# A change to a kernel

A Trainium2 kernel in raw Bass. Each change is traced through the code before it is run; then its result is given, and at the end why.

## The inputs

From the reference program:

~~~python
D_MODEL = 1024
BATCH = 1
SEQ = 1024
DEPTH = 1
DEC_BATCH = 1
DEC_SEQ = 64
PAST_LEN = 512
CHUNK = 64
D_MIX = D_MODEL
RW_WIDTH = D_MIX // 2
RW_HD = 64
RW_HEADS = RW_WIDTH // RW_HD
RW_W_RANK = 64
RW_A_RANK = 64
RW_G_RANK = 128
RW_COLS = 3 * RW_WIDTH + RW_W_RANK + RW_A_RANK + RW_G_RANK
RW_GN_EPS = 64e-5
DA_WIDTH = D_MIX - RW_WIDTH
DA_HEADS = 4
DA_HD = 64
DA_VD = 2 * DA_HD
DA_COLS = 3 * DA_WIDTH
DA_SCALE = 1.0 / math.sqrt(DA_HD)
ROT_DIM = DA_HD // 4
ROPE_THETA = 500000.0
Q_BLOCK = 128
IN_COLS = RW_COLS + DA_COLS
PEER_HEADS = 8
PEER_NKEYS = 128
PEER_N = PEER_NKEYS * PEER_NKEYS
PEER_DK = 256
PEER_HALF = PEER_DK // 2
PEER_TOPK = 16
PEER_BLOCK = 128
LN_EPS = 1e-5
ALPHA = (2.0 * DEPTH) ** 0.25
BETA = (8.0 * DEPTH) ** -0.25
kernel_name = 'hymba_rwkv7_diffattn_peer_stream_step'
~~~

The reference program's inputs, by name, type and shape:

~~~text
x_prompt: float32 [1, 1024, 1024]
x_sample: float32 [1, 64, 1024]
cache_k: float32 [1, 1, 512, 4, 128]
cache_v: float32 [1, 1, 512, 4, 128]
state_wkv: float32 [1, 1, 8, 64, 64]
state_shift: float32 [1, 1, 1, 1792]
ln_in_g: float32 [1024]
ln_in_b: float32 [1024]
w_in: float32 [1, 1024, 3328]
shift_mu: float32 [1, 1792]
rw_w0: float32 [1, 512]
rw_w2: float32 [1, 64, 512]
rw_a0: float32 [1, 512]
rw_a2: float32 [1, 64, 512]
rw_g2: float32 [1, 128, 512]
rw_kk: float32 [1, 512]
rw_ka: float32 [1, 512]
rw_rk: float32 [1, 8, 64]
rw_lnx_g: float32 [1, 512]
rw_lnx_b: float32 [1, 512]
da_lq1: float32 [1, 64]
da_lk1: float32 [1, 64]
da_lq2: float32 [1, 64]
da_lk2: float32 [1, 64]
da_subln_g: float32 [1, 128]
w_out: float32 [1, 1024, 1024]
ln1_g: float32 [1, 1024]
ln1_b: float32 [1, 1024]
peer_wq: float32 [1, 1024, 2048]
peer_subkeys: float32 [1, 8, 2, 128, 128]
peer_u: float32 [1, 16384, 1024]
peer_v: float32 [1, 16384, 1024]
ln2_g: float32 [1, 1024]
ln2_b: float32 [1, 1024]
~~~

## The kernel

This version passes the check below. Parts that the changes do not touch are left out, as marked.

~~~python
from contextlib import ExitStack
import math
import numpy as np
import concourse.bass as bass
from concourse import mybir
F32 = mybir.dt.float32
I32 = mybir.dt.int32
BF16 = mybir.dt.bfloat16
U32 = mybir.dt.uint32
ALU = mybir.AluOpType
ACT = mybir.ActivationFunctionType
AX = mybir.AxisListType
P = 128
D = 1024
KT = D // P
SEQ, DEC, PAST = 1024, 64, 512
CH = 64
HD = 64
RW = 512
NJ = RW // P
RW_COLS = 1792
DA = 512
ROT = 16
THETA = 500000.0
# ... lines 25 to 31 left out
SEG = 256
NCH = SEG // CH
NT = SEG // P
PIECE = 4
U_ROWS = 8
V_ROWS = 11
BESIDE = 20
QUAD = 32
EIGHTH = 8
MU, W0, A0, KKW, KAW, RKW, LXG, LXB, SHIFT, SUBG, LNG, LNB = 0, 14, 18, 22, 26, 30, 34, 38, 42, 56, 57, 65
NPAR = 73
# ... lines 43 to 48 left out
        self.n, self.sample, self.start, self.width = n, sample, start, width
        self.rows = min(width, P)
        self.tiles = (width + P - 1) // P
        self.chunks = width // CH
        self.last = sample or start + width == SEQ
# ... lines 54 to 59 left out
def main_steps(s):
    steps = [("embed", s, 0)]
# ... lines 62 to 126 left out
def cuts(kind, s, j):
# ... lines 128 to 135 left out
    if kind == "attn":
        steps = [("qkv", 4 / s.tiles, 0.5 / s.tiles)] * s.tiles + [("rope", 1, 1.5)]
# ... lines 138 to 176 left out
def ring_homes():
# ... lines 178 to 180 left out
    last, homes = [None] * (V_ROWS + U_ROWS), []
# ... lines 182 to 185 left out
        last[place] = n
# ... lines 187 to 203 left out
class Tally:
    def __init__(self, eng, own):
        self.eng, self.own, self.seen, self.made = eng, own, {}, 0
    def next(self, sem, n=1):
        self.seen[sem.name] = self.seen.get(sem.name, 0) + n
        self.eng.wait_ge(sem, self.seen[sem.name])
# ... lines 210 to 213 left out
    def link(self, ins):
        self.made += 1
        ins.then_inc(self.own, 1)
        self.eng.wait_ge(self.own, self.made)
    def told(self, ins, sem):
        ins.then_inc(sem, 1)
        self.next(sem)
def build(nc, ins, outs):
# ... lines 222 to 224 left out
    with ctx:
# ... lines 226 to 232 left out
        def part(*shape):
# ... lines 234 to 239 left out
        ident = part(P)
        eye2 = part(HD)
        ones2 = part(P)
        mean2 = part(P)
# ... lines 244 to 249 left out
        par = part(NPAR)
# ... lines 251 to 253 left out
        eps_gn = sb("eps_gn", [P, 1])
# ... lines 255 to 263 left out
        hT = sb("hT", [P, KT, SEG])
# ... lines 265 to 286 left out
        def carve(*shape):
            n = int(np.prod(shape))
            a = arena[:, top[0]:top[0] + n]
            top[0] += n
            assert top[0] <= ARENA, top[0]
            if len(shape) == 1:
                return a
            names = "abcd"[:len(shape)]
            kw = {c: v for c, v in zip(names[1:], shape[1:])}
            return a.rearrange(f"p ({' '.join(names)}) -> p {' '.join(names)}", **kw)
# ... lines 297 to 303 left out
        raw2 = carve(2, SEG + 1)
        dif = carve(SEG)
        top[0] = 3000
        x_in = carve(NT, D)
        top[0] = 0
        raw = carve(3, SEG + 1)
        delta = carve(SEG)
        lw = carve(SEG)
        cum = carve(SEG)
        a_t = carve(SEG)
        dec_n = carve(SEG)
        kk = carve(SEG)
        early_end = top[0] = max(top[0], 5 * SEG + 2 * NCH * CH + 3 * NCH * CH + SEG)
# ... lines 317 to 320 left out
        tok = carve(3, NCH, CH)
        yraw = carve(SEG)
        assert top[0] <= early_end
        top[0] = early_end
        rkv = carve(3, SEG)
# ... lines 326 to 333 stand in the diff
        bonus = carve(SEG)
        lt_ab = carve(NCH, 2, CH)
        mk_ak = carve(NCH, 2, CH)
        xt = carve(NCH, CH)
        p1s, us, s_out = (rkk[:, i * HD:(i + 1) * HD] for i in range(3))
        keysT = carve(SEQ)
        vals = carve(KT, P)
        qT = carve(SEG)
        qk = carve(NT, 2 * P)
        o_sq = carve(P)
        probs = carve(2, SEQ)
        by_cos, by_sin = (probs[:, 0, 512 * i:512 * i + NT * 4 * ROT].rearrange("p (g d) -> p g d", d=ROT) for i in range(2))
# ... lines 346 to 350 left out
        ss = carve(NT)
        rms = carve(NT)
# ... lines 353 to 356 left out
        qsT = carve(2, SEG)
# ... lines 358 to 360 left out
        scores = carve(NT, 2 * PH, NK)
        v16 = carve(NT, 2 * PH, TOPK)
# ... lines 363 to 366 left out
        t16 = carve(NT, PH, TOPK)
# ... lines 368 to 375 left out
        i16 = carve(NT, 2 * PH, TOPK).bitcast(U32)
        pos = carve(NT, PH, TOPK).bitcast(U32)
        posb = carve(4, PH * TOPK).bitcast(U32)
        skT = carve(2 * PH, NK)
        idx_f = carve(NT, SLOTS)
        top[0] = 9600
        lam_work = carve(HD)
        lam_in = carve(4, HD)
        pm = ctx.enter_context(nc.psum_tensor("pm", [P, 6, 512], F32))
        pacc = ctx.enter_context(nc.psum_tensor("pacc", [P, 2, 512], F32))
# ... lines 386 to 392 stand in the diff
            oT_full oT_read rms_ready h1_twin wset m_read q_full q_read qs_full qs_read idx_ready
            shift_full shift_read shift_stored idx_turned folded idx_t_ready u_used v_summed gelu_done
            weight_ready weight_turned spread_ready f_read mv2s sd2s y_ready y_stored lnm_in
            max_exp exp_ready topk_done""".split()
        S = {n: sem(n) for n in names}
# ... lines 398 to 400 left out
        PER_SEG_MAIN = 2 + NJ
        def enter(eng, me, kind, s, j):
            place = {"embed": 0, "rwkv": 1 + j, "attn": 1, "project": 1 + NJ}[kind]
            attn = NJ * s.n + {"embed": 0, "rwkv": 0, "attn": j, "project": NJ}[kind]
# ... lines 405 to 409 left out
        def leave(eng, me, chain="main"):
            eng.drain().then_inc(S[("abar_" if chain == "attn" else "bar_") + me], 1)
# ... lines 412 to 438 left out
        def sl(s, t):
            return slice(t * P, t * P + s.rows)
        def cols(s, c):
            return slice(c * CH, c * CH + CH)
        def halves():
            return (slice(0, HD), slice(HD, P))
        def x_rows(s, t):
            src = ins["x_sample"] if s.sample else ins["x_prompt"]
            return src[0, s.start + t * P:s.start + t * P + s.rows, :]
        RAW = ((1, 0), (2, 2), (0, 1))
        def column(k, x):
            return wts[:, k % 2, :, x * P:(x + 1) * P]
# ... lines 451 to 456 left out
        SETS = []
# ... lines 458 to 462 left out
        HOME = {x: i for i, x in enumerate(SETS[:2 * NJ + 1 + 9])}
        def set_number(kind, s, j, i=0):
            return s.n * (2 * NJ + 1) + 9 * pass_number(s, i if kind in ("out", "q") else 0) + HOME[kind, j]
        def weights_in(k):
            return 16 * (k // 2 + 1)
        @block.sync
        def _(sp):
            tl = Tally(sp, None)
            loaded = [0]
            def load_set(k):
                if k < len(SETS):
                    n = set_width(*SETS[k])
                    src = ins["sets"][HOME[SETS[k]], :, 0:KT * n].rearrange("p (k n) -> p k n", n=n)
                    sp.dma_start(wts[:, k % 2, :, 0:n], src).then_inc(S[f"w{k % 2}"], 16)
# ... lines 477 to 484 left out
            for kind, s, j in sp_steps:
                out_k, out_v = (k_s, v_s) if s.sample else (k_p, v_p)
                if kind == "embed":
# ... lines 488 to 490 left out
                    for t in range(s.tiles):
                        sp.dma_start(x_in[0:s.rows, t, :], x_rows(s, t)).then_inc(S[f"x_in{t}"], 16)
                        if t == 0:
                            if s.n == 0:
                                sp.dma_start(block_in[:, :], ins["block"]).then_inc(S["const_in"], 16)
                                sp.dma_start(lam_in[:, :, :], ins["lams"].rearrange("p (a b) -> p a b", b=HD)).then_inc(S["const_in"], 16)
                    if s.n == 0:
# ... lines 498 to 503 left out
                        sp.dma_start(state[:, 1, :, :], ins["state"].rearrange("p (j v) -> p j v", j=NJ)).then_inc(S["late_in"], 16)
# ... lines 505 to 522 left out
                elif kind == "attn":
# ... lines 524 to 539 left out
                    if not s.sample:
                        sp.dma_start(kt_d[j, :, s.past:s.past + s.width], keysT[:, s.past:s.past + s.width]).then_inc(S["kt_stored"], 16)
# ... lines 542 to 623 left out
        def _(act):
# ... lines 625 to 629 left out
            def spread_block(g, b):
# ... lines 631 to 636 left out
                src = wgt_t[:, 0:quads * QUAD].rearrange("p (a b) -> p a b", b=QUAD)[:, :, b * EIGHTH:(b + 1) * EIGHTH]
                act.activation(diagonal(n % 2, quads, b), src, ACT.Copy).then_inc(S["spread_ready"], 1)
# ... lines 639 to 645 left out
            def extra(kind, g):
# ... lines 647 to 652 left out
                elif kind == "close":
# ... lines 654 to 656 left out
                    if g > 0:
                        rows = TILES[g - 1][0].rows
                        tl.next(S["mv2s"])
                        act.activation(sd2[0:rows, :], mv2[0:rows, 1:2], ACT.Sqrt, bias=eps_ln[0:rows, :]).then_inc(S["sd2s"], 1)
# ... lines 661 to 671 left out
            def mixing(steps):
                for kind, s, j in steps:
                    if kind == "embed":
                        enter(act, "act", kind, s, j)
                        for t in range(s.tiles):
                            tl.next(S["mv"])
                            act.activation(sd1[0:s.rows], mv1[0:s.rows, 1:2], ACT.Sqrt, bias=eps_ln[0:s.rows, :]).then_inc(S["sd"], 1)
                            for i in range(2):
# ... lines 680 to 682 left out
                                for k in range(4 * i, 4 * i + 4):
                                    x = act.activation(hT[:, k, sl(s, t)], pm[:, i, k % 4 * P:k % 4 * P + s.rows], ACT.Identity,
                                                       bias=par[:, LNB + k:LNB + k + 1], scale=par[:, LNG + k:LNG + k + 1])
                                x.then_inc(S["t_read"], 1)
                            yield "tile"
                        if s.n == 0:
                            act.wait_ge(S["const_in"], 32)
                            act.activation(prev[:, 1, :], par[:, SHIFT:SHIFT + 14], ACT.Copy)
# ... lines 691 to 695 left out
                        for x in range(2):
                            copy_row(raw2[:, x, :], pm[:, 2 + x, 0:s.width], s, 12 + x, "lora_full").then_inc(S["lora_read"], 1)
                        yield "lora"
                        tl.next(S["lora_mixed"])
                        act.activation(wl_al[0:64, 0:s.width], wl_al[0:64, 0:s.width], ACT.Tanh)
                        act.activation(gate_in[:, 0:s.width], gate_in[:, 0:s.width], ACT.Sigmoid)
                        leave(act, "act")
                        yield "end"
                    elif kind == "rwkv":
                        w = s.width
                        for x, bank in RAW:
                            copy_row(raw[:, x, :], pm[:, bank, 0:w], s, 4 * x + j, "raw_full").then_inc(S["raw_read"], 1)
                        enter(act, "act", kind, s, j)
                        tl.next(S["lo_full"])
                        act.activation(lw[:, 0:w], pm[:, 0, 0:w], ACT.Sigmoid, bias=par[:, W0 + j:W0 + j + 1]).then_inc(S["lo_sig"], 1)
                        tl.next(S["lo_full"])
                        act.activation(a_t[:, 0:w], pm[:, 2, 0:w], ACT.Sigmoid, bias=par[:, A0 + j:A0 + j + 1]).then_inc(S["lo_sig"], 1)
                        tl.next(S["lo_full"])
                        act.activation(g_t[:, 0:w], pm[:, 1, 0:w], ACT.Copy).then_inc(S["lo_sig"], 1)
# ... lines 715 to 721 stand in the diff
                        yield "decay"
                        yield "grams"
                        tl.next(S["tok_full"])
                        act.activation(tok[:, 0:2, 0:s.chunks, :],
                                       pm[:, 1, :].rearrange("p (x c n) -> p x c n", x=2, c=NCH)[:, :, 0:s.chunks, :],
                                       ACT.Copy).then_inc(S["tok_read"], 1)
                        tl.next(S["tok_full"])
                        act.activation(tok[:, 2, 0:s.chunks, :], pm[:, 2, 0:w].rearrange("p (c n) -> p c n", n=CH),
                                       ACT.Copy).then_inc(S["tok_read"], 1)
                    elif kind == "levels":
                        for l in range(1, 6):
                            tl.next(S["z_full"])
                            act.activation(zs[:, 0:s.chunks, :], pm[:, 1, 0:s.width].rearrange("p (c n) -> p c n", n=CH),
                                           ACT.Copy).then_inc(S["z_read"], 1)
                            if l < 5:
                                tl.next(S["xm_full"])
                                act.activation(xm[:, 0:s.chunks, :], pm[:, 2, 0:s.width].rearrange("p (c n) -> p c n", n=CH),
                                               ACT.Copy).then_inc(S["x_ready"], 1)
                            tl.next(S["xz_full"])
                            act.activation(xt[:, 0:s.chunks, :], pm[:, 0, 0:s.width].rearrange("p (c n) -> p c n", n=CH),
                                           ACT.Copy).then_inc(S["xt_ready"], 1)
                            yield "level"
                    elif kind == "chunks":
                        w = s.width
                        st = state[:, 1 if s.sample else 0, j, :]
                        for c in range(s.chunks):
                            tl.next(S["p1_full"])
                            act.activation(p1s, pm[:, 0, 0:HD], ACT.Copy).then_inc(S["p1_read"], 1)
                            yield "p1"
                            tl.next(S["u_full"])
                            act.activation(us, pm[:, 1, 0:HD], ACT.Copy).then_inc(S["u_read"], 1)
                            yield "u"
                            tl.next(S["s_full"])
                            act.activation(st, pm[:, 2, 0:HD], ACT.Copy, scale=dec_i[:, c, CH:CH + 1]).then_inc(S["st_new"], 1)
                            if c == s.chunks - 1:
                                tl.next(S["y_full"])
                                act.activation(yraw[:, 0:w], pm[:, 0, SEG:SEG + w], ACT.Copy).then_inc(S["y_read"], 1)
# ... lines 759 to 765 stand in the diff
                        leave(act, "act")
                        yield "variance"
                        yield "end"
                    elif kind == "attn":
# ... lines 770 to 776 left out
                        for t in range(s.tiles):
                            tl.next(S["qkT_full"])
                            bank = 5 - 2 * t
                            act.activation(qT[:, sl(s, t)], pm[:, bank, 0:s.rows], ACT.Copy, scale=DA_SCALE).then_inc(S["qkT_read"], 1)
                            act.activation(keysT[:, s.past + t * P:s.past + t * P + s.rows], pm[:, bank, P:P + s.rows],
                                           ACT.Copy).then_inc(S["qkT_read"], 1)
                        yield "rope"
                        for t in range(s.tiles):
                            r, nk = s.rows, s.past + t * P + s.rows
                            for which in maps(s, t):
                                yield "scores"
                                tl.next(S["max_ready"])
                                for c in which:
                                    x = act.activation(probs[0:r, c, 0:nk], score_map(s, t, c), ACT.Exp, bias=negm[0:r, c:c + 1],
# ... lines 791 to 794 left out
                            for b in range((nb + 3) // 4):
                                bank = 5 - 2 * b
# ... lines 797 to 811 left out
                        act.activation(rms[0:r, 0:s.tiles], ss[0:r, 0:s.tiles], ACT.Sqrt, bias=eps_ln[0:r, :], scale=1.0 / P).then_inc(S["rms_ready"], 1)
                        yield "scale"
                        tl.next(S["oT_full"])
                        act.activation(mixT[:, NJ + j, 0:s.width], pm[:, 4, P:P + s.width], ACT.Copy, scale=sub_scale[:, :]).then_inc(S["oT_read"], 1)
# ... lines 816 to 823 left out
                    elif kind == "norm":
                        for t in s.passes[j]:
                            tl.next(S["mv"])
                            act.activation(sd3[0:s.rows], mv3[0:s.rows, 1:2], ACT.Sqrt, bias=eps_ln[0:s.rows, :]).then_inc(S["sd"], 1)
# ... lines 828 to 853 left out
                    elif kind == "topk":
# ... lines 855 to 864 left out
                        if j == s.tiles - 1:
                            leave(act, "act")
            interleave({c: mixing(STEPS[c]) for c in STEPS}, u_part, v_part, extra)
        @block.tensor
        def _(pe):
# ... lines 870 to 873 left out
            def dense(out, lhs, rhs, more=False):
                for k in range(KT):
                    x = pe.matmul(out, lhs(k), rhs(k), start=(k == 0), stop=(k == KT - 1 and not more))
                return x
            def transpose_tile(s, t, src, bank, later):
                for i in range(2):
                    if later:
                        tl.next(S["t_read"])
                    for k in range(4):
                        x = pe.transpose(pm[:, bank + i, k * P:k * P + s.rows], src[0:s.rows, (4 * i + k) * P:(4 * i + k + 1) * P],
                                         ident[0:s.rows, 0:s.rows])
                    x.then_inc(S["t_full"], 1)
            def per_head(bank, col, width, lhs, rhs, start=True, stop=True):
# ... lines 887 to 892 stand in the diff
            def u_part(g, q, part):
                pass
            def v_part(g, q, c):
                n = pieces_before(g) + q
                b, left = divmod(q, block_pieces(g))
# ... lines 898 to 900 left out
                for k in range(PIECE):
# ... lines 902 to 907 left out
                    x = pe.matmul(pacc[out, c, :], spread_w[:, blocks % 2, quad, place % EIGHTH, :], row[:, c * 512:(c + 1) * 512],
                                  start=(place == 0), stop=(place == QUAD - 1), skip_group_check=True)
                    if c == 1:
                        x.then_inc(S["v_summed"], 1)
            def extra(kind, g):
                if kind == "open" and g > 0:
                    rows = TILES[g - 1][0].rows
                    if g > 1:
                        pe.wait_ge(S["f_read"], g - 1)
                    pe.wait_ge(S["weight_ready"], g)
                    if folds(g - 1) == 1:
                        x = pe.transpose(pacc[:, 0, 0:rows], wgt[0:rows, :], ident[0:rows, 0:rows])
                    else:
# ... lines 921 to 930 stand in the diff
                        enter(pe, "pe", kind, s, j)
                        k0 = set_number("embed", s, 0)
                        for t in range(s.tiles):
                            tl.next(S["h_ready"])
                            transpose_tile(s, t, x_in[:, t, :], 0, t > 0)
                            yield "tile"
                        if s.n > 0:
                            old = SEGMENTS[s.n - 1]
                            for t in range(old.tiles):
                                pe.wait_ge(S["idx_ready"], old.first_tile + t + 1)
                                x = pe.transpose(pm[:, 5, t * P:t * P + old.rows], idx_f[0:old.rows, t, :], ident[0:old.rows, 0:old.rows])
                            x.then_inc(S["idx_turned"], old.tiles)
                        tl.next(S["t_read"], 2)
                        pe.wait_ge(S[f"w{k0 % 2}"], weights_in(k0))
                        for x in range(2):
                            dense(pm[:, 2 + x, 0:s.width], lambda k: column(k0, x)[:, k, :], lambda k: hT[:, k, 0:s.width]
                                  ).then_inc(S["lora_full"], 1)
                        leave(pe, "pe")
                        yield "lora"
                        yield "end"
                    elif kind == "rwkv":
                        w = s.width
                        if j == 0:
# ... lines 954 to 956 left out
                            for x, bank in RAW:
                                raw_row(s, j, x, bank)
                        enter(pe, "pe", kind, s, j)
                        c = slice(j * P, (j + 1) * P)
                        for bank, m, x in ((0, lora_wa[0:64, c], wl_al[0:64, 0:w]), (2, lora_wa[64:128, c], wl_al[64:128, 0:w]),
                                           (1, lora_g[:, c], gate_in[:, 0:w])):
                            tl.next(S["raw_read"])
                            pe.matmul(pm[:, bank, 0:w], m, x, start=True, stop=True).then_inc(S["lo_full"], 1)
# ... lines 965 to 975 stand in the diff
                        for c in range(s.chunks):
                            x = per_head(2, c * P, P, kt[:, cols(s, c)], kr[:, c].rearrange("p a t -> p (a t)"))
                        x.then_inc(S["g_full"], 1)
                        for c in range(s.chunks):
                            per_head(0, c * CH, CH, kr[:, c, 0, :], bt[:, cols(s, c)])
                        pe.matmul(pm[:, 0, SEG:SEG + w], ones2[:, :], rkk[:, 0:w], start=True, stop=True).then_inc(S["g_full"], 1)
                        yield "grams"
                        tl.next(S["g_read"])
                        for n, src in enumerate((kt, bt)):
                            for c in range(s.chunks):
                                for h in halves():
                                    x = pe.matmul(pm[h, 1, n * SEG + c * CH:n * SEG + (c + 1) * CH], src[h, cols(s, c)], ident[h, h],
                                                  start=True, stop=True, skip_group_check=True)
                        x.then_inc(S["tok_full"], 1)
                        tl.next(S["g_read"])
                        for c in range(s.chunks):
                            for h in halves():
                                x = pe.matmul(pm[h, 2, cols(s, c)], rkv[h, 2, cols(s, c)], ident[h, h],
                                              start=True, stop=True, skip_group_check=True)
                        x.then_inc(S["tok_full"], 1)
                        tl.next(S["join_ready"])
                        tl.next(S["tok_read"], 2)
                    elif kind == "levels":
                        for l in range(1, 6):
                            w = s.width
                            tl.next(S["x_first" if l == 1 else "x_ready"])
                            for c in range(s.chunks):
                                x = per_head(1, c * CH, CH, joins[:, l - 1, c, :], xm[:, c, :])
                            x.then_inc(S["z_full"], 1)
# ... lines 1005 to 1017 left out
                    elif kind == "chunks":
                        st = state[:, 1 if s.sample else 0, j, :]
                        tl.next(S["xt_ready"])
                        for c in range(s.chunks):
                            if c > 0:
                                tl.next(S["st_new"])
                            per_head(0, 0, HD, kr[:, c, 0, :], st, True, False)
                            per_head(0, 0, HD, mk_ak[:, c, 0, :], tok[:, 2, c, :], False, True).then_inc(S["p1_full"], 1)
                            yield "p1"
                            tl.next(S["p1_read"])
                            per_head(1, 0, HD, xt[:, c, :], p1s).then_inc(S["u_full"], 1)
                            pe.matmul(pm[:, 2, 0:HD], ident[:, :], st, start=True, stop=False, skip_group_check=True)
                            per_head(2, 0, HD, tok[:, 0, c, :], tok[:, 2, c, :], False, False)
                            per_head(0, SEG + c * CH, CH, st, kr[:, c, 1, :], True, False)
                            per_head(0, SEG + c * CH, CH, tok[:, 2, c, :], mk_ak[:, c, 1, :], False, False)
                            yield "u"
                            tl.next(S["u_read"])
                            per_head(2, 0, HD, tok[:, 1, c, :], us, False, True).then_inc(S["s_full"], 1)
                            x = per_head(0, SEG + c * CH, CH, us, lt_ab[:, c, 1, :], False, True)
# ... lines 1037 to 1040 left out
                        w = s.width
                        tl.next(S["y_read"])
                        pe.matmul(pm[:, 2, 0:w], mean2[:, :], yraw[:, 0:w], start=True, stop=True).then_inc(S["mean_full"], 1)
                        if s.last:
                            for h in halves():
                                x = pe.matmul(pm[h, 0, 0:HD], st[h], ident[h, h], start=True, stop=True)
                            x.then_inc(S["out_full"], 1)
                        elif j + 1 < NJ:
# ... lines 1049 to 1065 stand in the diff
                    elif kind == "attn":
                        enter(pe, "pe", kind, s, j)
                        k0 = set_number("attn", s, j)
                        pe.wait_ge(S[f"w{k0 % 2}"], weights_in(k0))
                        for t in range(s.tiles):
                            dense(pm[0:s.rows, 3 + t, 0:3 * P], lambda k: hT[:, k, sl(s, t)],
                                  lambda k: wts[:, k0 % 2, k, :]).then_inc(S["qkv_full"], 1)
                            yield "qkv"
                        for t in range(s.tiles):
                            tl.next(S["roped"])
                            for n in range(2):
                                x = pe.transpose(pm[:, 5 - 2 * t, n * P:n * P + s.rows], qk[0:s.rows, t, n * P:(n + 1) * P],
                                                 ident[0:s.rows, 0:s.rows])
# ... lines 1079 to 1083 left out
                        for t in range(s.tiles):
# ... lines 1085 to 1087 left out
                            for which in maps(s, t):
                                if which == (1,):
                                    tl.next(S["half_ready"])
                                for c in which:
                                    hc = halves()[c]
                                    for n in range(0, nk, 512):
                                        m = min(512, nk - n)
                                        bank = 3 + (c if len(which) > 1 else n // 512)
# ... lines 1096 to 1122 left out
                    elif kind == "project":
                        if j == 0:
                            enter(pe, "pe", kind, s, j)
                        for i in range(3):
                            k0 = set_number("out", s, i, j)
                            pe.wait_ge(S[f"w{k0 % 2}"], weights_in(k0))
# ... lines 1129 to 1142 left out
                    elif kind == "query":
                        def query(c):
                            k0 = set_number("q", s, c // 3, j)
                            if c % 3 == 0:
                                pe.wait_ge(S[f"w{k0 % 2}"], weights_in(k0))
                            dense(pm[:, c % 2, own], lambda k: column(k0, c % 3)[:, k, :], lambda k: hT[:, k, own]).then_inc(S["q_full"], 1)
# ... lines 1149 to 1165 left out
                        if s.last:
                            pe.transpose(pm[0:14, 4, 0:P], prev[:, 1 if s.sample else 0, :], ident[:, :]).then_inc(S["shift_full"], 1)
                    elif kind == "topk":
# ... lines 1169 to 1171 left out
                        if s.sample:
# ... lines 1173 to 1175 left out
                            for f, h in enumerate(halves()):
                                pe.matmul(pm[h, 4, 0:n], ident[0:s.rows, 0:s.rows], idx_f[0:s.rows, j, f * n:(f + 1) * n], start=True, stop=True,
                                          skip_group_check=True)
# ... lines 1179 to 1187 left out
        def _(v):
# ... lines 1189 to 1210 left out
            def layer_norm(x, stats, mv, sd, r, gain, said, dev, ready, src=None, landed=False):
                src = x if src is None else src
# ... lines 1213 to 1241 left out
            def extra(kind, g):
# ... lines 1243 to 1246 left out
                elif kind == "close":
# ... lines 1248 to 1252 left out
                    if g < len(TILES):
# ... lines 1254 to 1258 left out
                        v.tensor_tensor(wgt[:, 0:n], dots[:, 0:n], gates[:, seg.n % 2, t, 0:n], ALU.mult).then_inc(S["weight_ready"], 1)
# ... lines 1260 to 1262 left out
            def mixing(steps):
                for kind, s, j in steps:
                    if kind == "embed":
                        enter(v, "dve", kind, s, j)
                        for t in range(s.tiles):
# ... lines 1268 to 1270 left out
                            tl.told(v.tensor_scalar(x, x, mv1[0:s.rows, 0:1], sd1[0:s.rows], ALU.subtract, ALU.mult), S["h_ready"])
# ... lines 1272 to 1275 left out
                        for x, dst in enumerate((wl_al, gate_in)):
                            tl.next(S["lora_read"])
                            shift(dst[:, 0:s.width], raw2[:, x, :], s.width, par[:, MU + 12 + x:MU + 13 + x], dif)
                        v.drain().then_inc(S["lora_mixed"], 1)
                        leave(v, "dve")
                        yield "end"
                    elif kind == "rwkv":
                        enter(v, "dve", kind, s, j)
                        w = s.width
# ... lines 1285 to 1290 left out
                        for x, bank in RAW:
                            tl.next(S["raw_read"])
                            c = 4 * x + j
                            shift(rkv[:, x, 0:w], raw[:, x, :], w, par[:, MU + c:MU + c + 1], delta)
                            if x == 1:
                                tl.link(v.tensor_scalar(kk[:, 0:w], K, par[:, KKW + j:KKW + j + 1], None, ALU.mult))
                                tl.told(v.tensor_tensor(sq[:, 0:w], kk[:, 0:w], kk[:, 0:w], ALU.mult), S["sq_ready"])
                        yield "shifted"
# ... lines 1299 to 1313 stand in the diff
                        tl.link(v.tensor_tensor(kr[:, 0:s.chunks, 1, :], chunked(R), dec_i[:, 0:s.chunks, 1:CH + 1], ALU.mult))
                        tl.link(v.tensor_tensor(kt[:, 0:w], K, dec_n[:, 0:w], ALU.mult))
                        tl.told(v.tensor_tensor(bt[:, 0:w], sq[:, 0:w], dec_n[:, 0:w], ALU.mult), S["kr_ready"])
                        n = s.chunks
                        def gram(bank, width):
                            return pm[:, bank, 0:n * width].rearrange("p (c t) -> p c t", t=width)
                        mask = causal[:, :, :].rearrange("p a t -> p (a t)")[:, None, :].to_broadcast([P, n, P])
                        yield "grams"
                        tl.next(S["g_full"])
                        tl.told(v.tensor_tensor(lt_ab[:, 0:n].rearrange("p c a t -> p c (a t)"), gram(1, P), mask, ALU.mult), S["g_read"])
                        tl.next(S["g_full"])
                        tl.told(v.tensor_tensor(mk_ak[:, 0:n].rearrange("p c a t -> p c (a t)"), gram(2, P), mask, ALU.mult), S["g_read"])
                        tl.next(S["g_full"])
                        eye = eye2[:, None, :].to_broadcast([P, n, CH])
                        tl.link(v.tensor_tensor(xm[:, 0:n, :], gram(0, CH), first_lo[:, None, :].to_broadcast([P, n, CH]), ALU.mult))
                        tl.link(v.tensor_tensor(xm[:, 0:n, :], xm[:, 0:n, :], eye, ALU.add))
                        tl.link(v.tensor_tensor(xt[:, 0:n, :], lt_ab[:, 0:n, 0, :], lower[:, 0, None, :].to_broadcast([P, n, CH]), ALU.mult))
                        tl.told(v.tensor_tensor(xt[:, 0:n, :], xt[:, 0:n, :], eye, ALU.add), S["x_first"])
                        tl.told(v.tensor_tensor(joins[:, :, 0:n, :], lt_ab[:, None, 0:n, 0, :].to_broadcast([P, 5, n, CH]),
                                                lower[:, 1:6, None, :].to_broadcast([P, 5, n, CH]), ALU.mult), S["join_ready"])
                        tl.told(v.tensor_tensor(bonus[:, 0:w], pm[:, 0, SEG:SEG + w], V, ALU.mult), S["bon_read"])
# ... lines 1335 to 1337 left out
                    elif kind == "chunks":
                        w = s.width
                        for c in range(s.chunks):
                            yield "p1"
                            yield "u"
                            yield "state"
                        yield "mean"
                        tl.next(S["mean_full"])
                        tl.link(v.tensor_tensor(yraw[:, 0:w], yraw[:, 0:w], pm[:, 2, 0:w], ALU.subtract))
# ... lines 1347 to 1354 stand in the diff
                        yield "end"
                    elif kind == "attn":
                        enter(v, "dve", kind, s, j)
                        for t in range(s.tiles):
                            yield "qkv"
                        r = s.rows
                        for t in range(s.tiles):
                            tl.next(S["qkv_read"])
                            x = qk[0:r, t, :].rearrange("p (g d) -> p g d", d=HD)[:, :, 0:ROT].rearrange("p g (a d) -> p g a d", a=2)
                            for i, out in enumerate((by_cos, by_sin)):
                                factor = rope[0:r, s.first_tile + t, None, None, 8 * i:8 * i + 8].to_broadcast([r, 4, 2, 8])
                                tl.link(v.tensor_tensor(out[0:r, 4 * t:4 * t + 4, :].rearrange("p g (a d) -> p g a d", a=2), x, factor, ALU.mult))
                        x, g = qk[0:r, 0:s.tiles, :].rearrange("p t (g d) -> p (t g) d", d=HD), slice(0, 4 * s.tiles)
# ... lines 1368 to 1482 left out
def rope_tables():
    half = ROT // 2
    pos = np.concatenate([np.arange(SEQ), PAST + np.arange(DEC)]).astype(np.float32)
    inv = np.power(np.float32(THETA), -np.arange(half, dtype=np.float32) * np.float32(2.0 / ROT)).astype(np.float32)
    ang = pos[:, None] * inv[None, :]
    both = np.concatenate([np.cos(ang), np.sin(ang)], 1).astype(np.float32)
# ... lines 1489 to 1519 left out
def kernel(**inputs):
# ... lines 1521 to 1524 left out
    for name in _INS:
        arrays[f"in_{name}"] = np.ascontiguousarray(inputs[name])
        ins[name] = nc.dram_tensor(f"in_{name}", arrays[f"in_{name}"].shape, F32, kind="ExternalInput").ap()
# ... lines 1528 to 1534 left out
    for name, x in laid.items():
        arrays[f"in_{name}"] = np.ascontiguousarray(x, dtype=np.float32)
        ins[name] = nc.dram_tensor(f"in_{name}", arrays[f"in_{name}"].shape, F32, kind="ExternalInput").ap()
# ... lines 1538 to 1541 left out
~~~

## The check

Each version is built for the chip and then run in the instruction-level simulator with its race detector on. The run must end, and the outputs must be finite and agree with the reference within bounds. A version can fail by a data race, a semaphore race, a deadlock, NaN or inf, wrong values, a read of memory that it has not written, or a refusal by the build. The simulator fills memory that was never written with NaN and refuses most reads of bytes that still belong to an earlier tile.

## Change 1, to the kernel above

~~~diff
--- before.py
+++ after.py
@@ -326,8 +326,9 @@
         g_t = carve(SEG)
         dec_i = carve(NCH, CH + 1)
         sq = carve(SEG)
-        nrm = carve(SEG)
         rkk = carve(SEG)
+        inv_k = carve(2 * NT)
+        inv_y = carve(2 * NT)
         kr = carve(NCH, 2, CH)
         kt = carve(SEG)
         bt = carve(SEG)
@@ -386,7 +387,7 @@
         names = """own_dve own_act own_pool own_pe bar_sp bar_act bar_pe bar_dve abar_sp abar_act abar_pe abar_dve sk_in keys_found g_read bon_read half_ready const_in late_in consts
             lam_ready lam_exp_ready x_in0 x_in1 w0 w1 mv sd h_ready t_full t_read
             lora_full lora_read lora_mixed raw_full raw_read lo_full lo_sig cum_ready exps sq_ready n2_full
-            nrm_ready kr_ready g_full masked tok_full tok_read join_ready x_ready z_full z_read
+            nrm_ready inv_k_ready inv_k_full inv_y_ready inv_y_full inv_y_read kr_ready g_full masked tok_full tok_read join_ready x_ready z_full z_read
             xz_full x_first xt_ready xm_full p1_full p1_read u_full u_read s_full st_new y_full y_read mean_full ysq_ready var_full
             ysd out_full out_read st_stored hist qkv_full qkv_read roped kv_stored qkT_full
             qkT_read kt_stored sc_full max_ready prob_ready att_ready attT_full attT_read o_full o_read o_ready
@@ -715,7 +716,7 @@
                         yield "raw"
                         yield "shifted"
                         tl.next(S["n2_full"])
-                        act.activation(nrm[:, 0:w], pm[:, 0, 0:w], ACT.Sqrt).then_inc(S["nrm_ready"], 1)
+                        act.activation(inv_k[0:s.rows, 0:2 * s.tiles], pm[0:s.rows, 0, 0:2 * s.tiles], ACT.Sqrt).then_inc(S["nrm_ready"], 1)
                         tl.next(S["cum_ready"])
                         act.activation(dec_i[:, 0:s.chunks, 1:CH + 1], cum[:, 0:w].rearrange("p (c t) -> p c t", t=CH), ACT.Exp, scale=DECAY)
                         act.activation(dec_n[:, 0:w], cum[:, 0:w], ACT.Exp, scale=-DECAY).then_inc(S["exps"], 1)
@@ -759,7 +760,8 @@
                             yield "state"
                         yield "mean"
                         tl.next(S["var_full"])
-                        act.activation(nrm[:, 0:w], pm[:, 1, 0:w], ACT.Sqrt, bias=eps_gn[:, :]).then_inc(S["ysd"], 1)
+                        act.activation(inv_y[0:s.rows, 0:2 * s.tiles], pm[0:s.rows, 1, 0:2 * s.tiles], ACT.Sqrt,
+                                       bias=eps_gn[0:s.rows, :]).then_inc(S["ysd"], 1)
                         if s.last:
                             tl.next(S["out_full"])
                             act.activation(s_out, pm[:, 0, 0:HD], ACT.Copy).then_inc(S["out_read"], 1)
@@ -887,6 +889,16 @@
                 for h in halves():
                     x = pe.matmul(pm[h, bank, col:col + width], lhs[h], rhs[h], start=start, stop=stop, skip_group_check=True)
                 return x
+            def head_sums(s, bank, src, heads):
+                for t in range(s.tiles):
+                    x = pe.matmul(pm[0:s.rows, bank, 2 * t:2 * t + 2], src[:, sl(s, t)], heads[:, 0:P:HD], start=True, stop=True, skip_group_check=True)
+                return x
+            def over_channels(s, bank, inv):
+                for t in range(s.tiles):
+                    for i, h in enumerate(halves()):
+                        x = pe.matmul(pm[h, bank, SEG + t * P:SEG + t * P + s.rows], inv[0:s.rows, 2 * t + i:2 * t + i + 1].to_broadcast([s.rows, HD]),
+                                      ident[0:s.rows, 0:s.rows], start=True, stop=True, skip_group_check=True)
+                return x
             def keep_block(bank, w, old):
                 pe.matmul(pm[:, bank, 0:w], ident[:, :], old.rearrange("p c n -> p (c n)")[:, 0:w], start=True, stop=False,
                           skip_group_check=True)
@@ -921,10 +933,15 @@
                         for h in halves():
                             x = pe.matmul(pacc[h, 0, 0:rows], wgt[h, 0:u_slots(g - 1)], ident[h, h], start=True, stop=True, skip_group_check=True)
                     x.then_inc(S["weight_turned"], 1)
-            def raw_row(s, j, x, bank):
+            def raw_row(s, j, x, bank, part=None):
                 k = set_number("rwkv", s, j)
-                pe.wait_ge(S[f"w{k % 2}"], weights_in(k))
-                dense(pm[:, bank, 0:s.width], lambda n: column(k, x)[:, n, :], lambda n: hT[:, n, 0:s.width]).then_inc(S["raw_full"], 1)
+                if part != 1:
+                    pe.wait_ge(S[f"w{k % 2}"], weights_in(k))
+                steps = range(KT) if part is None else range(5) if part == 0 else range(5, KT)
+                for n in steps:
+                    i = pe.matmul(pm[:, bank, 0:s.width], column(k, x)[:, n, :], hT[:, n, 0:s.width], start=(n == 0), stop=(n == KT - 1))
+                if part != 0:
+                    i.then_inc(S["raw_full"], 1)
             def mixing(steps):
                 for kind, s, j in steps:
                     if kind == "embed":
@@ -965,11 +982,12 @@
                         yield "raw"
                         tl.next(S["sq_ready"])
                         tl.next(S["lo_sig"], 3)
-                        pe.matmul(pm[:, 0, 0:w], ones2[:, :], sq[:, 0:w], start=True, stop=True).then_inc(S["n2_full"], 1)
+                        head_sums(s, 0, sq, ones2).then_inc(S["n2_full"], 1)
                         yield "shifted"
+                        tl.next(S["inv_k_ready"])
+                        over_channels(s, 0, inv_k).then_inc(S["inv_k_full"], 1)
                         yield "decay"
                         tl.next(S["kr_ready"])
-                        tl.next(S["nrm_ready"])
                         for c in range(s.chunks):
                             x = per_head(1, c * P, P, bt[:, cols(s, c)], kr[:, c].rearrange("p a t -> p (a t)"))
                         x.then_inc(S["g_full"], 1)
@@ -1049,17 +1067,22 @@
                             raw_row(s, j + 1, *RAW[0])
                         yield "mean"
                         tl.next(S["ysq_ready"])
-                        pe.matmul(pm[:, 1, 0:w], mean2[:, :], sq[:, 0:w], start=True, stop=True).then_inc(S["var_full"], 1)
+                        head_sums(s, 1, sq, mean2).then_inc(S["var_full"], 1)
+                        early = not s.last and j + 1 < NJ
+                        if early:
+                            raw_row(s, j + 1, *RAW[1], part=0)
+                        yield "variance"
+                        tl.next(S["inv_y_ready"])
+                        over_channels(s, 1, inv_y).then_inc(S["inv_y_full"], 1)
                         leave(pe, "pe")
-                        if not s.last and j + 1 < NJ:
-                            raw_row(s, j + 1, *RAW[1])
-                        yield "variance"
+                        if early:
+                            raw_row(s, j + 1, *RAW[1], part=1)
                         if s.last:
                             tl.next(S["out_read"])
                             if j + 1 < NJ:
                                 raw_row(s, j + 1, *RAW[0])
                                 raw_row(s, j + 1, *RAW[1])
-                        tl.next(S["ysd"])
+                        tl.next(S["inv_y_read"])
                         if j + 1 < NJ:
                             raw_row(s, j + 1, *RAW[2])
                         yield "end"
@@ -1299,15 +1322,17 @@
                         tl.next(S["lo_sig"])
                         tl.told(v.tensor_tensor_scan(cum[:, 0:w], restart[:, 0:w], lw[:, 0:w], 0.0, ALU.mult, ALU.add), S["cum_ready"])
                         tl.link(v.memset(dec_i[:, :, 0:1], 1.0))
+                        tl.next(S["nrm_ready"])
+                        norms = inv_k[0:s.rows, 0:2 * s.tiles]
+                        tl.link(v.tensor_scalar(norms, norms, 1e-12, None, ALU.max))
+                        tl.told(v.reciprocal(norms, norms), S["inv_k_ready"])
                         tl.next(S["lo_sig"], 2)
                         tl.link(v.tensor_scalar(delta[:, 0:w], a_t[:, 0:w], par[:, KAW + j:KAW + j + 1], one_minus_ka[:, j:j + 1], ALU.mult, ALU.add))
                         tl.link(v.tensor_tensor(K, K, delta[:, 0:w], ALU.mult))
                         tl.link(v.scalar_tensor_tensor(rkk[:, 0:w], K, par[:, RKW + j:RKW + j + 1], R, ALU.mult, ALU.mult))
                         yield "decay"
-                        tl.next(S["nrm_ready"])
-                        tl.link(v.tensor_scalar(nrm[:, 0:w], nrm[:, 0:w], 1e-12, None, ALU.max))
-                        tl.link(v.reciprocal(nrm[:, 0:w], nrm[:, 0:w]))
-                        tl.link(v.tensor_tensor(kk[:, 0:w], kk[:, 0:w], nrm[:, 0:w], ALU.mult))
+                        tl.next(S["inv_k_full"])
+                        tl.link(v.tensor_tensor(kk[:, 0:w], kk[:, 0:w], pm[:, 0, SEG:SEG + w], ALU.mult))
                         tl.link(v.scalar_tensor_tensor(sq[:, 0:w], kk[:, 0:w], -1.0, a_t[:, 0:w], ALU.mult, ALU.mult))
                         tl.next(S["exps"])
                         tl.link(v.tensor_tensor(kr[:, 0:s.chunks, 0, :], chunked(kk[:, 0:w]), dec_i[:, 0:s.chunks, 0:CH], ALU.mult))
@@ -1347,8 +1372,11 @@
                         tl.told(v.tensor_tensor(sq[:, 0:w], yraw[:, 0:w], yraw[:, 0:w], ALU.mult), S["ysq_ready"])
                         yield "variance"
                         tl.next(S["ysd"])
-                        tl.link(v.reciprocal(nrm[:, 0:w], nrm[:, 0:w]))
-                        tl.link(v.scalar_tensor_tensor(yraw[:, 0:w], yraw[:, 0:w], par[:, LXG + j:LXG + j + 1], nrm[:, 0:w], ALU.mult, ALU.mult))
+                        spreads = inv_y[0:s.rows, 0:2 * s.tiles]
+                        tl.told(v.reciprocal(spreads, spreads), S["inv_y_ready"])
+                        tl.next(S["inv_y_full"])
+                        tl.told(v.scalar_tensor_tensor(yraw[:, 0:w], yraw[:, 0:w], par[:, LXG + j:LXG + j + 1], pm[:, 1, SEG:SEG + w],
+                                                       ALU.mult, ALU.mult), S["inv_y_read"])
                         tl.link(v.scalar_tensor_tensor(yraw[:, 0:w], yraw[:, 0:w], par[:, LXB + j:LXB + j + 1], bonus[:, 0:w], ALU.add, ALU.add))
                         tl.link(v.tensor_tensor(mixT[:, j, 0:w], yraw[:, 0:w], g_t[:, 0:w], ALU.mult))
                         leave(v, "dve")
~~~

### Trace

1. The diff in order:
   - The arena loses `nrm` (256 floats) and gains `inv_k` and `inv_y` (4 each), and `rkk` moves.
   - Five semaphores are added.
   - ScalarE's two Sqrts now work on `[rows, 2*tiles]` of banks 0 and 1.
   - `head_sums` and `over_channels` are new.
   - `raw_row` gains `part`.
   - TensorE in rwkv uses bank 0, and its wait on `nrm_ready` goes.
   - TensorE at the end of chunks uses bank 1, opens bank 2 early, leaves later, and waits on `inv_y_read` instead of `ysd`.
   - VectorE inverts the small tiles and reads its factors from PSUM at column SEG.

2. Arena. `early_end` is max(771+6*256=2307, 1280+512+768+256=2816) = 2816. Then `rkv` ends at 3584, `g_t` at 3840, `dec_i` (260) at 4100, `sq` at 4356 and `rkk` at 4612. `inv_k` is 4612..4616, `inv_y` 4616..4620, and `kr` starts at 4620. `xt` ends at 7180 instead of 7428, and `keysT` follows. Does the 248-float shift create a new alias? `x_in` (3000..5048) stays below `keysT`, so the two chains remain disjoint there. `lam_work` and `lam_in` (9600..9920) used to meet `qT` and `qk`. Now `qk` (9484..9996) covers both. Its writer comes after attn's `enter` either way. The later resets are in lines left out, so nothing is concluded from them.

3. `head_sums` shapes, full segment (s.rows=128, tiles=2). For t=0, lhsT is `src[:, 0:128]` and rhs is `heads[:, 0:P:HD]`, columns 0 and 64. The output is `[128,2]` at columns 0:2, and t=1 gives 2:4. By its use as a per-head sum, `ones2` is block-wise, so its columns 0 and 64 select the two heads; `mean2` likewise. For the sample (rows 64, tiles 1) the output is `[64,2]`. Contraction is over 128 channels in both cases. The second `start=True` clears only bits in the bank, not data, per the Trainium skill's PSUM page, and neither group is continued.

4. `over_channels` shapes. lhsT is `inv[0:rows, 2t+i]` broadcast to `[rows,64]`, and rhs is the identity `[rows,rows]`. The output `[64,rows]` at partitions h holds inv[token] for head i on each channel. Columns are 256..384 and 384..512, inside the bank; for the sample, 256..320. Index 2t+i matches the layout written in step 3. Every column read at `SEG:SEG+w` is written on all 128 partitions. A zero step on a TensorE SBUF operand's free dimension is an ordinary element step.

5. The norm chain. TensorE waits `sq_ready` and three `lo_sig`, so ScalarE has finished reading bank 0, then increments `n2_full`. ScalarE waits for it, writes `inv_k`, and increments `nrm_ready`. VectorE waits, links the max, then runs `told(reciprocal, inv_k_ready)`. TensorE waits `inv_k_ready` and writes bank 0 at SEG.
   - Does the dropped TensorE wait on `nrm_ready` expose bank 0? `inv_k_ready` follows `nrm_ready` on VectorE, so ScalarE's read is over before TensorE writes there.
   - VectorE reads the factors after `inv_k_full`, and that read precedes `kr_ready`. The gram and `ones2` matmuls that overwrite bank 0 wait on `kr_ready`. Closed.

6. Can that chain deadlock under the interleaving? TensorE issues the sums before its "shifted" yield. ScalarE and VectorE do their parts after "shifted" and before "decay". TensorE waits in that same span. VectorE has already signalled `cum_ready` and `sq_ready` before it blocks. ScalarE's three sigmoid and copy instructions precede its Sqrt, and ScalarE waits on `cum_ready` only after the Sqrt. There is no cycle. `inv_k_full` is produced before "decay" and consumed after it.

7. The variance chain. VectorE links its subtraction, squares, and signals `ysq_ready`. TensorE writes bank 1 columns 0:4, whose earlier `us` reader finished at `u_read`. ScalarE reads with `eps_gn` and increments `ysd`. After "variance", VectorE inverts and signals `inv_y_ready`. TensorE writes bank 1 at 256.. and increments `inv_y_full`. VectorE multiplies and signals `inv_y_read`. RAW[2] is `(0, 1)`, so it targets bank 1, and it now waits for `inv_y_read`, which comes after both ScalarE's and VectorE's reads. The `ysd` replacement is stronger than the old wait. TensorE's position after "variance" matches VectorE's, so no wait points backwards.

8. Early bank 2. RAW[1] is `(2, 2)`. Part 0 runs n=0..4 with start at n=0; part 1 runs n=5..7 with stop at n=7. Together that is 8 products and one `raw_full`. Between them `over_channels` issues `start=True`, in bank 1. The PSUM page limits the clear to the output's bank, so bank 2's sum survives. The other chain visible across the yield uses banks 3 to 5, and the stream parts use `pacc`. The previous reader of bank 2, VectorE's mean subtraction, is linked before `ysq_ready`, on which part 0 depends. Nothing reads bank 2 before `raw_full`.

9. Could part 0 wait for weights whose load needs TensorE's later `leave`? For a segment that is not last, `raw_row(s, j + 1, *RAW[0])` has already waited on the same set before "mean", so the wait is satisfied. For a last segment `early` is false and the whole rows still come after `leave` and `out_read`. At j=3 `early` is false and no row is issued. Part 1 therefore never runs without part 0, and its missing weight wait is covered.

10. Reuse across j. TensorE's `leave` follows `over_channels`, so its reads of `inv_k` and `inv_y` drain before it signals. ScalarE's next Sqrt sits after `enter`. The raw copies ScalarE makes before `enter` write arena 0..771, away from the new tiles, and read banks 0, 2 and 1 only after `raw_full`. In a last segment ScalarE reads bank 0 while VectorE reads bank 1: different banks.

11. Engine rules and same-engine order. The changed VectorE instructions with a PSUM operand have one each (`pm[:, 0, SEG:...]` or `pm[:, 1, SEG:...]`), with the other tensor in SBUF, as the PSUM page requires. `norms` is linked between max and reciprocal. `told` waits on its own semaphore, so `yraw` is complete before the next operation. PSUM writes are fp32. The visible name lists plus five stay below the 256 on the core, of which some are reserved. `1e-12` is applied to the norm before inversion as before, and the variance has its epsilon, so neither reciprocal sees zero.

12. Weighing. No printed access is left unordered, and both orientations give the right head and token. The riskiest new access is the accumulation in bank 2 left open across a yield and across `over_channels`; it is closed by bank 1 in `over_channels(s, 1, inv_y)`. The other is RAW[2] over bank 1, closed by `tl.next(S["inv_y_read"])`. Residual doubt lies in arena placement in lines left out. The forecast is a pass.

Verdict before the run: it passes the check (chance of passing: 88 in 100).

### Result

The version passed the check. It also gave the right result on a Trainium2 chip.

## Why change 1 passed

A near version failed with a data race:

~~~text
PsumBankConflict: PSUM bank conflict (core 0): DVE READ(pm) and the earlier PE WRITE(pm) both use PSUM bank 1, partitions 0-31, and nothing orders them: the earlier instruction is PE instruction #363 and engine DVE is only synchronized with PE instructions through #358.
Prior Instruction I-13567 :  PE Matmult out=[dt.float32@pm_set+512:[[3072, 128], [1, 256]]] in=[dt.float32@hT_set+1024:[[2048, 128], [1, 256]], dt.float32@wts_set+4608:[[6144, 128], [1, 128]]] start_tensor_calc=False stop_tensor_calc=False tile_size=(128, 128) tile_position=(0, 0) 
[cut]
~~~

From that version to this one (the hunks that bear on the fault; 2 others are left out):

~~~diff
--- before.py
+++ after.py
@@ -388,5 +388,5 @@
             lam_ready lam_exp_ready x_in0 x_in1 w0 w1 mv sd h_ready t_full t_read
             lora_full lora_read lora_mixed raw_full raw_read lo_full lo_sig cum_ready exps sq_ready n2_full
-            nrm_ready inv_k_ready inv_k_full inv_y_ready inv_y_full kr_ready g_full masked tok_full tok_read join_ready x_ready z_full z_read
+            nrm_ready inv_k_ready inv_k_full inv_y_ready inv_y_full inv_y_read kr_ready g_full masked tok_full tok_read join_ready x_ready z_full z_read
             xz_full x_first xt_ready xm_full p1_full p1_read u_full u_read s_full st_new y_full y_read mean_full ysq_ready var_full
             ysd out_full out_read st_stored hist qkv_full qkv_read roped kv_stored qkT_full
@@ -1075,4 +1083,5 @@
                                 raw_row(s, j + 1, *RAW[0])
                                 raw_row(s, j + 1, *RAW[1])
+                        tl.next(S["inv_y_read"])
                         if j + 1 < NJ:
                             raw_row(s, j + 1, *RAW[2])
@@ -1367,6 +1376,6 @@
                         tl.told(v.reciprocal(spreads, spreads), S["inv_y_ready"])
                         tl.next(S["inv_y_full"])
-                        tl.link(v.scalar_tensor_tensor(yraw[:, 0:w], yraw[:, 0:w], par[:, LXG + j:LXG + j + 1], pm[:, 1, SEG:SEG + w],
-                                                       ALU.mult, ALU.mult))
+                        tl.told(v.scalar_tensor_tensor(yraw[:, 0:w], yraw[:, 0:w], par[:, LXG + j:LXG + j + 1], pm[:, 1, SEG:SEG + w],
+                                                       ALU.mult, ALU.mult), S["inv_y_read"])
                         tl.link(v.scalar_tensor_tensor(yraw[:, 0:w], yraw[:, 0:w], par[:, LXB + j:LXB + j + 1], bonus[:, 0:w], ALU.add, ALU.add))
                         tl.link(v.tensor_tensor(mixT[:, j, 0:w], yraw[:, 0:w], g_t[:, 0:w], ALU.mult))
~~~

The easiest place to break is bank 1 after the variance. `over_channels(s, 1, inv_y)` writes the factors there, VectorE reads `pm[:, 1, SEG:SEG + w]`, and `raw_row(s, j + 1, *RAW[2])` then fills the same bank. TensorE's `tl.next(S["inv_y_read"])` keeps this right: VectorE's multiply raises that semaphore, so the row starts only after the read.

In the kernel before the change ScalarE was the only reader of the variance in bank 1, and `tl.next(S["ysd"])` covered it. The near version lacks the new wait. Its message names a TensorE write at `pm_set+512`, which is bank 1. `hT_set+1024` is n = 4 (4 × 256), and `wts_set+4608` is 3072 + 4 × 384, so x = 0. That is the fifth product of `RAW[2]`, `(0, 1)`. The VectorE read is not printed; it is likely the multiply from bank 1.

The row writes columns 0 to 255 and the factors lie in 256 to 511, so no bytes are shared. The deciding rule, in the message and in the Trainium skill's PSUM page, is that two engines must be ordered by bank and quadrant. The PSUM page says such a collision is an error on trn2. The passing version was right on a chip; the near version on a chip: not run.

The trace in hindsight. The forecast was right. Step 7 decided it: it puts `inv_y_read` after both ScalarE's and VectorE's reads of bank 1, and step 12 names the RAW[2] risk again. The arena sums in step 2 recount correctly (2816, 4620, 7180, 9484 to 9996), but its words on the writer of `qk` rest on lines left out. The pass settles the doubt about arena placement for this run, and the open accumulation in bank 2 across the yield also ran correctly.

To carry over. When a change adds a second engine as a reader of a PSUM bank, check that the next TensorE write to that bank waits for that reader too, even where the columns differ; the old wait on the first reader does not cover it.
